# A change to a kernel

A Trainium2 kernel in raw Bass. Each change is traced through the code before it is run; then its result is given, and at the end why.

## The inputs

From the reference program:

~~~python
D_MODEL = 1024
BATCH = 1
SEQ = 512
DEPTH = 2
DEC_BATCH = 8
DEC_SEQ = 4
PAST_LEN = 2048
PAGE_SIZE = 128
HG_HEADS = 4
HG_DK = 128
HG_DV = 128
HG_CHUNK = 64
DA_HEADS = 4
DA_DK = 64
DA_DV = 2 * DA_DK
Q_BLOCK = 128
ROPE_THETA = 500000.0
ROT_DIM = DA_DK // 4
N_GROUPS = 4
EXPERTS_PER_GROUP = 4
N_EXPERTS = N_GROUPS * EXPERTS_PER_GROUP
TOP_K_IN_GROUP = 2
EXPERT_FF = D_MODEL // 2
NORM_EPS = 1e-6
NEG = -1e30
F_MIN = 1e-30
HG_OUT = HG_HEADS * HG_DV
DA_OUT = DA_HEADS * DA_DV
MIX_WIDTH = HG_OUT + DA_OUT
_W = [HG_HEADS * HG_DK, HG_HEADS * HG_DK, HG_HEADS * HG_DV, HG_HEADS * HG_DV,
      DA_HEADS * 2 * DA_DK, DA_HEADS * 2 * DA_DK, DA_HEADS * DA_DV]
IN_SPLITS = [int(v) for v in np.cumsum(_W)[:-1]]
IN_WIDTH = int(sum(_W))
kernel_name = "hymba_hgrn2_diffattn_hmoe_step"
_drawn_inputs = setup_inputs
def setup_inputs(seed: int = 0) -> dict:
    key = jax.random.key(seed)
    ks = jax.random.split(key, 24)
    f32 = jnp.float32
    n_pages = PAST_LEN // PAGE_SIZE
    n_used = DEC_BATCH * n_pages
    n_pool = n_used + n_used // 4
    def nrm(k, shape, s):
        return jax.random.normal(k, shape, f32) * s
    page_table = jax.random.permutation(ks[5], n_pool)[:n_used].reshape(DEC_BATCH, n_pages).astype(jnp.int32)
    return {
        "x_prompt": nrm(ks[0], (BATCH, SEQ, D_MODEL), 1.0),
        "x_sample": nrm(ks[1], (DEC_BATCH, DEC_SEQ, D_MODEL), 1.0),
        "cache_k": nrm(ks[2], (DEPTH, n_pool, PAGE_SIZE, DA_HEADS, 2 * DA_DK), 1.0),
        "cache_v": nrm(ks[3], (DEPTH, n_pool, PAGE_SIZE, DA_HEADS, DA_DV), 1.0),
        "state_hgrn": nrm(ks[4], (DEPTH, DEC_BATCH, HG_HEADS, HG_DK, HG_DV), 0.5),
        "page_table": page_table,
        "attn_norm_w": 1.0 + nrm(ks[6], (DEPTH, D_MODEL), 0.02),
        "w_in": nrm(ks[7], (DEPTH, D_MODEL, IN_WIDTH), D_MODEL ** -0.5),
        "hgrn_lb": nrm(ks[8], (DEPTH, HG_HEADS * HG_DK), 0.5),
        "hgrn_norm_w": 1.0 + nrm(ks[9], (DEPTH, HG_DV), 0.02),
        "diff_lambda": nrm(ks[10], (DEPTH, 4, DA_DK), 0.1),
        "diff_norm_w": 1.0 + nrm(ks[11], (DEPTH, DA_DV), 0.02),
        "w_o": nrm(ks[12], (DEPTH, MIX_WIDTH, D_MODEL), MIX_WIDTH ** -0.5),
        "ffn_norm_w": 1.0 + nrm(ks[13], (DEPTH, D_MODEL), 0.02),
        "w_r1": nrm(ks[14], (DEPTH, D_MODEL, N_GROUPS), D_MODEL ** -0.5),
        "b_r1": nrm(ks[15], (DEPTH, N_GROUPS), 0.01),
        "w_r2": nrm(ks[16], (DEPTH, D_MODEL, N_EXPERTS), D_MODEL ** -0.5),
        "b_r2": nrm(ks[17], (DEPTH, N_EXPERTS), 0.01),
        "w_gate": nrm(ks[18], (DEPTH, N_EXPERTS, D_MODEL, EXPERT_FF), D_MODEL ** -0.5),
        "w_up": nrm(ks[19], (DEPTH, N_EXPERTS, D_MODEL, EXPERT_FF), D_MODEL ** -0.5),
        "w_down": nrm(ks[20], (DEPTH, N_EXPERTS, EXPERT_FF, D_MODEL), EXPERT_FF ** -0.5),
        "final_norm_w": 1.0 + nrm(ks[21], (D_MODEL,), 0.02),
    }
def setup_inputs(seed=0):
    import zlib
    import numpy as np
    out = dict(_drawn_inputs(seed))
    spreads = {}
    factors = {'hgrn_norm_w': 2.831, 'b_r1': 3.037, 'b_r2': 7.903, 'final_norm_w': 2.739}
    for name, (base, spread) in spreads.items():
        noise = np.random.default_rng([zlib.crc32(name.encode()), seed]).standard_normal(out[name].shape)
        drawn = base * np.exp(spread * noise) if base else spread * noise
        out[name] = jnp.asarray(drawn.astype(out[name].dtype))
    for name, factor in factors.items():
        out[name] = (out[name] * factor).astype(out[name].dtype)
    return out
~~~

## The kernel

This version passes the check below. Parts that the changes do not touch are left out, as marked.

~~~python
import math
from contextlib import ExitStack
import concourse.bass as bass
from concourse import mybir
import numpy as np
ALU = mybir.AluOpType
ACT = mybir.ActivationFunctionType
F32 = mybir.dt.float32
U32 = mybir.dt.uint32
I32 = mybir.dt.int32
AX = mybir.AxisListType.X
L, D, S, DB, DT = 2, 1024, 512, 8, 4
H, DK, HD = 4, 64, 128
PAST, PAGE = 2048, 128
NPG = PAST // PAGE
P = 128
NS = DB * DT
TOK = S + NS
PT = S // P
NT = PT + 1
# ... lines 21 to 23 left out
C = 16
NB = S // C
EPS = 1e-6
NEG = -1e30
# ... lines 28 to 31 left out
HALF = TOK // 2
# ... lines 33 to 40 left out
def constants():
# ... lines 42 to 44 left out
    for i in range(PT):
        pos[:, i] = np.arange(P) + i * P
    pos[:NS, PT] = PAST + np.arange(NS) % DT
# ... lines 48 to 57 stand in the diff
        "ident": (p == f), "cmask": np.where(f <= p, 0.0, NEG), "ones": np.ones((P, P)),
        "tri": (p < f), "iota": np.broadcast_to(f, (P, P)),
        "cos": np.concatenate([cos, cos], -1).reshape(P, -1),
# ... lines 61 to 74 left out
    return np.concatenate([np.asarray(a, np.float32) for a in blocks.values()], 1), at
# ... lines 76 to 84 left out
def weight_plan():
# ... lines 86 to 92 left out
    where, count = {}, [0] * 6
    for what, l, j, slot in plan:
        count[slot] += 1
        where[(what, l, j)] = (slot, count[slot])
    return plan, where
SPLITS = (4, 5, 6, 1, 2, 0, 3)
def build(nc, t_in, t_out):
    cst_np, at = constants()
    items = hgrn_items()
    plan, where = weight_plan()
    ctx = ExitStack()
    with ctx:
        def sb(name, n, dt=F32):
            return ctx.enter_context(nc.sbuf_tensor(name, [P, n], dt))
        def sem(name):
            return ctx.enter_context(nc.semaphore(name))
        bank = [ctx.enter_context(nc.psum_tensor(f"bank{i}", [P, 512], F32)) for i in range(8)]
        hid_a = sb("hid", NT * D)
        xT_a = sb("xT", DC * TOK)
        w_a = sb("wslots", 4 * 4096)
        h_a = sb("hgrn", 5 * H * TOK)
        t_a = sb("heads", 2 * H * S + NT * W5)
# ... lines 115 to 118 left out
        oT = xT
# ... lines 120 to 122 left out
        ident, ones, iota = con("ident"), con("ones"), con("iota")
        cosT = con("cos").rearrange("p (i n) -> p i n", i=NT)
        sinT = con("sin").rearrange("p (i n) -> p i n", i=NT)
        smask = con("smask").rearrange("p (b n) -> p b n", b=DB)
        def wslot(s):
            return w_a[:, 4096 * s:4096 * (s + 1)] if s < 4 else h_a[:, 4096 * (s - 4):4096 * (s - 3)]
# ... lines 129 to 136 stand in the diff
            return a[:, h, 0:S].rearrange("p (b c) -> p b c", c=C)
        qT = t_a[:, 0:2048].rearrange("p (h n) -> p h n", h=H)
        kT = t_a[:, 2048:4096].rearrange("p (h n) -> p h n", h=H)
        vtok = t_a[:, 4096:4096 + NT * W5].rearrange("p (i n) -> p i n", i=NT)
# ... lines 141 to 148 left out
        pv_ = [m_a[:, 1024 + 512 * i:1536 + 512 * i] for i in range(2)]
        Fq = m_a[:, 2048:2560]
        khat = m_a[:, 2560:3072]
        itok = m_a[:, 3072:3584]
        ktok_m = [m_a[:, 3584 + 512 * i:4096 + 512 * i] for i in range(2)]
# ... lines 154 to 162 stand in the diff
        smk = [t_a[0:NS, 3072 + 512 * i:3584 + 512 * i] for i in range(2)]
        xe = [t_a[:, 1024 * i:1024 * (i + 1)] for i in range(2)]
        xeT = [t_a[:, 2048 + 1024 * i:3072 + 1024 * i].rearrange("p (c n) -> p c n", c=DC) for i in range(2)]
# ... lines 166 to 172 left out
        used = [0]
# ... lines 174 to 178 left out
        def small(name, shape, dt=F32):
            n = int(np.prod(shape))
            a = smalls[:, used[0]:used[0] + n]
            used[0] += n
# ... lines 183 to 189 stand in the diff
        lbr = small("lb_raw", (L, H))
        lbe = small("lb_exp", (L, H))
        lb = small("lb", (L, H))
# ... lines 193 to 197 left out
        nlam = small("minus_lambda", (L,))
# ... lines 199 to 206 left out
        mx = small("row_max", (2, 2))
        rl = small("row_inv", (2, 2))
# ... lines 209 to 219 stand in the diff
        sP = shaped(m_a[:, 2944:3072], (H, DB, DT))
        sK = shaped(m_a[:, 3072:3200], (H, DB, DT))
        sA = shaped(m_a[:, 3200:3328], (H, DB, DT))
# ... lines 223 to 249 left out
        y_d = nc.dram_tensor("y_scratch", [YROWS + 1, D], F32, kind="Internal").ap()
        par = sem("params_loaded")
# ... lines 252 to 258 stand in the diff
        tp_ps, tp_ok, roped, qk_ps, qk_ok = (sem(x) for x in ("tok_proj_psum", "tok_proj_ready", "roped", "qk_t_psum", "qk_t_ready"))
        st_k = [sem(f"k_stored{i}") for i in range(3)]
        st_v = sem("v_stored")
        fp_ps, fp_ok, fk_ok = sem("feat_proj_psum"), sem("feat_proj_ready"), sem("gates_ready")
# ... lines 263 to 271 stand in the diff
        sh_t, sh_m, sh_ps, sh_s, sh_bcp, sh_p = (
            sem(x) for x in ("sh_t_psum", "sh_masked", "sh_psum", "sh_state", "sh_band_psum", "sh_prod"))
        sh_in = [sem(f"sh_state_in{i}") for i in range(2)]
        sh_st = [sem(f"sh_stored{i}") for i in range(2)]
        nsq, nps, nrt, o_ok = (sem(x) for x in ("n_squares", "n_sums_psum", "n_roots", "o_ready"))
        wo_ps, wo_add = sem("wo_psum"), sem("wo_added")
        lg_ps, lg_ok, rexp, msk_ok, pos_ps, psel_ok, sel_ok, id_ps, id_ok, rk_ok = (
            sem(x) for x in ("logits_psum", "logits_ready", "route_exps", "masks_ready", "slots_psum", "slots_ready", "sel_ready", "ids_psum", "ids_ready", "rows_ready"))
        xe_in = [sem(f"xe_gathered{i}") for i in range(2)]
        xe_ps, xe_ok, gu_ps, si_ok, hg_ok, ht_ps, ht_ok, y_ps, y_ok = (
            sem(x) for x in ("xe_t_psum", "xe_t_ready", "gate_up_psum", "silu_ready", "h_ready", "h_t_psum", "h_t_ready", "y_psum", "y_ready"))
        y_st = [sem(f"y_stored{i}") for i in range(2)]
        yg_in = [sem(f"y_gathered{i}") for i in range(3)]
        xw, xg, xv, xp, xa = ([sem(f"extra_{w}{l}") for l in range(L)] for w in ("weights", "gathered", "dve", "pe", "act"))
        passed = sem("extra_waits_passed")
        zero_st = sem("zero_row_stored")
# ... lines 288 to 294 stand in the diff
                return (tp_ps, 15 * l + NT * (j + 1)) if j < 3 else (fp_ps, 32 * l + 8 * (j - 2))
            if what == "out":
                return wo_ps, 10 * l + NT * (j + 1)
            if what == "down":
                return y_ps, 2 * (NE * l + j) + 2
            return gu_ps, 2 * (NE * l + j) + (1 if what == "gate" else 2)
# ... lines 301 to 312 left out
        def _(sp):
            with nc.allow_non_contiguous_dma(reason="small parameter columns"):
                sp.dma_start(cst[:, :], t_in["constants"]).then_inc(par, 16)
                for i in range(NT):
                    src = t_in["x_prompt"][0, tok(i), :] if i < PT else t_in["x_sample"].rearrange("b t d -> (b t) d")
                    sp.dma_start(hid[0:rows(i), i, :], src).then_inc(xl[i], 16)
                def load_w(n):
# ... lines 320 to 324 left out
                    if what == "in":
                        src = t_in["w_in"][l, :, SPLITS[j] * W5:(SPLITS[j] + 1) * W5]
                    elif what == "out":
                        src = t_in["w_o"][l, :, j * W5:(j + 1) * W5]
                    else:
                        src = t_in["w_" + what][l, j]
# ... lines 331 to 344 left out
                sp.dma_start(brt[:, :, 0:NG], t_in["b_r1"].rearrange("(o l) n -> o l n", o=1).to_broadcast([P, L, NG])).then_inc(par, 16)
                sp.dma_start(brt[:, :, NG:], t_in["b_r2"].rearrange("(o l) n -> o l n", o=1).to_broadcast([P, L, NE])).then_inc(par, 16)
                sp.dma_start(ptab[0:1, :], t_in["page_table"].rearrange("(o b) j -> o (b j)", o=1)).then_inc(par, 16)
                for n in range(1, 4):
                    load_w(n)
                sp.wait_ge(par, 16 * (NPAR + 1))
                per = len(plan) // L
# ... lines 352 to 373 stand in the diff
                            sp.wait_ge(o_ok, 6 * (l + 1))
                        load_w(l * per + 9 + q)
                    def extra(t):
                        e = sp.value_load(exi[0:1, bass.ds(t, 1)], min_val=0, max_val=NE - 1)
                        for slot, what, ch in ((2, "gate", DC), (3, "up", DC), (4, "down", 4)):
                            sp.dma_start(wslot(slot).rearrange("p (c n) -> p c n", c=ch),
                                         t_in["w_" + what][l, bass.ds(e, 1)].rearrange("o (c p) n -> p (o c) n", p=P)).then_inc(xw[l], 16)
# ... lines 381 to 386 left out
        def _(pe):
            mm, tr = nc.tensor.matmul, nc.tensor.transpose
# ... lines 389 to 464 left out
            def page_turn(l, s):
                g = l * DB * NPG + s
                pe.wait_ge(kl[s % NK], 16 * (l * (DB * NPG // NK) + s // NK + 1))
                if g >= 2:
                    pe.wait_ge(kt_ok, g - 1)
# ... lines 470 to 523 stand in the diff
                if kind == "prep":
                    if hh >= 1:
                        pe.wait_ge(hclose, hh)
# ... lines 527 to 529 left out
                elif kind == "band":
                    g = C * hh + n
# ... lines 532 to 538 stand in the diff
                    for i in range(PT):
                        x = tr(bank[6][:, i * P:(i + 1) * P], khat[:, i * P:(i + 1) * P], ident)
                    x.then_inc(hkt, 1)
                elif kind == "round":
                    if n == 0:
                        pe.wait_ge(hkt_ok, hh + 1)
                    else:
                        pe.wait_ge(hS, NB * hh + 4 * n)
                    for k in range(4):
# ... lines 548 to 554 left out
                        if k == 1:
                            pe.wait_ge(hU, 2 * ((NB // 4) * hh + n) + 1)
                    if n >= 1:
                        inter(l, h, n - 1)
                elif kind == "close":
                    inter(l, h, NB // 4 - 1)
# ... lines 561 to 568 stand in the diff
                    pe.wait_ge(hS, NB * hh + b)
                    x = mm(bank[7][:, b * C:(b + 1) * C], sring[b % 8], Fq[:, b * C:(b + 1) * C], start=True, stop=True)
                x.then_inc(hO, 1)
            def hgrn_sample(l):
                pe.wait_ge(hclose, (l + 1) * H)
# ... lines 574 to 582 left out
                for b in range(DB):
                    B = l * DB + b
# ... lines 585 to 654 left out
            for l in range(L):
# ... lines 656 to 684 left out
                pe.wait_ge(od_ok, PT * (l + 1))
                pe.wait_ge(pa_od, 16 * (l + 1))
                pe.wait_ge(pa_exp, 16 * (l + 1))
# ... lines 688 to 705 stand in the diff
                    feature_sums(l, n)
                pe.wait_ge(o_ok, 6 * (l + 1))
# ... lines 708 to 786 left out
        def _(act):
            A = nc.scalar.activation
            steps = [0]
            def link(ins):
                steps[0] += 1
                ins.then_inc(ac, 1)
                act.wait_ge(ac, steps[0])
# ... lines 794 to 807 left out
            for l in range(L):
                norm_roots(2 * l)
                for n in range(15):
# ... lines 811 to 813 left out
                    if s < 2:
                        if n >= 3:
                            act.wait_ge(qk_ps, 10 * l + n - 2)
                        if l or n >= 8:
                            per = [sum(1 for x in range(5, 10) if x % 3 == k) for k in range(3)]
                            done = per[n % 3] * l + sum(1 for x in range(5, n) if x % 3 == n % 3)
                            if done:
                                act.wait_ge(st_k[n % 3], 16 * done)
                        dst = qkt[n % 3][0:r, :]
                    else:
                        dst = vtok[0:r, i, :]
                    A(dst, bank[2 + n % 2][0:r, :], ACT.Copy).then_inc(tp_ok, 1)
                for g in range(32):
# ... lines 827 to 829 left out
                    src = bank[6 + g % 2][:, 0:HALF]
# ... lines 831 to 840 left out
                for v in range(16 + 3):
                    if v < 16:
# ... lines 843 to 847 left out
                        for c in range(2):
                            x = A(e_p[u % 2][c][:, 0:w], bank[c + 2 * (u % 2)][:, 0:w], ACT.Exp,
                                  bias=mx[:, u % 2, c:c + 1], accum_out=ls[:, u % 2, c:c + 1])
                        x.then_inc(pa_exp, 1)
                    if 2 <= v < 18:
# ... lines 853 to 857 left out
                        A(aT[u % 2][:, 0:w], bank[4 + u % 2][:, 0:w], ACT.Copy).then_inc(pa_ate, 1)
                act.wait_ge(od_sq, l + 1)
                A(rt16[:, :, :], ssq16[:, :, :], ACT.Sqrt, bias=con("eps"), scale=1.0 / HD).then_inc(od_rt, 1)
# ... lines 861 to 876 stand in the diff
                    act.wait_ge(nps, g + 1)
                    if n >= 2:
                        act.wait_ge(o_ok, g - 1)
                    A(ev[n % 2][:, 0:w], bank[6 + n % 2][:, 0:w], ACT.Sqrt, bias=con("eps"), scale=1.0 / HD).then_inc(nrt, 1)
                norm_roots(2 * l + 1)
                act.wait_ge(lg_ok, NT * (l + 1) + l + 1)
                A(r4[:, 0], r4[:, 0], ACT.Exp).then_inc(rexp, 1)
# ... lines 884 to 917 left out
        def _(dve):
            V = nc.vector
            made = {}
            def link(ins, signal=dv):
                made[signal.name] = made.get(signal.name, 0) + 1
                ins.then_inc(signal, 1)
                dve.wait_ge(signal, made[signal.name])
# ... lines 925 to 941 left out
            def norm(m):
                for i in range(NT):
                    norm_tile(m, i)
                    if i >= 1:
# ... lines 946 to 952 stand in the diff
            for l in range(L):
                link(V.tensor_tensor(lbe[:, l], lbr[:, l], lbt[:, 0], ALU.subtract))
# ... lines 955 to 982 left out
            def qk_out(l, n):
# ... lines 984 to 986 left out
                src = bank[4 + n % 2][:, :].rearrange("p (h n) -> p h n", h=H)[:, :, 0:r]
                if n < NT:
                    dst = qT[:, :, tok(i)] if i < PT else qTs[:, :, :]
                    link(V.tensor_scalar(dst, src, DK ** -0.5, None, ALU.mult), qk_ok)
                else:
                    dst = kT[:, :, tok(i)] if i < PT else kTs[:, :, :]
                    link(V.tensor_copy(dst, src), qk_ok)
            def hgrn(l, item):
                kind, h, n = item
                hh = l * H + h
                E0 = blk(k_h, h)
                if kind == "prep":
                    dve.wait_ge(hi_t, hh + 1)
                    link(V.tensor_copy(itok, bank[6][:, :]), hi_ok)
                    band_prod(l, h, 0)
                elif kind == "band":
                    if n + 1 < C:
                        band_prod(l, h, n + 1)
                    w = C - n
                    dve.wait_ge(hbc, C * hh + n + 1)
                    src = bank[5][:, 0:NB * w].rearrange("p (b c) -> p b c", c=w)
                    o = oT[:, h, 0:S].rearrange("p (b c) -> p b c", c=C)
                    if n == 0:
                        link(V.tensor_tensor(o, src, blk(i_h, h), ALU.mult), hacc)
                    else:
                        t = tmp[:, 0:NB * w].rearrange("p (b c) -> p b c", c=w)
                        x = V.tensor_tensor(t, src, blk(i_h, h)[:, :, 0:w], ALU.mult)
                        link(x, hacc)
                        dve.wait_ge(hacc, C * hh + n + 1)
# ... lines 1016 to 1042 left out
            def band_prod(l, h, n):
                hh = l * H + h
                g = C * hh + n
                dve.wait_ge(hE, g + 1)
                if n >= 2:
                    dve.wait_ge(hbc, g - 1)
# ... lines 1049 to 1087 stand in the diff
                link(V.tensor_copy(sF[:, :, :, 0], f[:, :, :, 0]))
                for t in range(1, DT):
                    link(V.tensor_tensor(sF[:, :, :, t], sF[:, :, :, t - 1], f[:, :, :, t], ALU.mult))
                at_ = 0
                for d in range(DT):
                    src = k if d == 0 else sE[:, H * (d % 2):H * (d % 2) + H]
# ... lines 1094 to 1098 left out
                    dst = pv_[0][:, at_:at_ + H * DB * w].rearrange("p (h b t) -> p h b t", h=H, t=w)
# ... lines 1100 to 1112 left out
                for d in range(DT):
                    w = DT - d
                    src = bank[2][:, at_:at_ + H * DB * w].rearrange("p (h b t) -> p h b t", h=H, t=w)
# ... lines 1116 to 1121 left out
                for b in range(DB):
                    B = l * DB + b
# ... lines 1124 to 1128 left out
                    link(V.tensor_scalar(smk[b % 2], sktok, con("batch", NS)[:, b:b + 1], None, ALU.mult), sh_m)
# ... lines 1130 to 1259 left out
            for l in range(L):
                norm(2 * l)
                for n in range(15):
                    if n < 10:
# ... lines 1264 to 1273 stand in the diff
                    V.tensor_scalar(k_h[:, h, :], k_h[:, h, :], omlb[:, l, h:h + 1], None, ALU.mult)
                    link(V.tensor_scalar(f_h[:, h, :], f_h[:, h, :], F_MIN, None, ALU.max), fk_ok)
# ... lines 1276 to 1308 left out
                for i in range(PT):
                    o = od[:, i, :].rearrange("p (h n) -> p h n", h=H)
                    link(V.tensor_tensor(o, o, rt16[:, i, :].unsqueeze(2).to_broadcast([P, H, HD]), ALU.mult), od_n)
                for i in range(PT):
# ... lines 1313 to 1323 stand in the diff
                feature_norms(l)
                for n in range(10):
# ... lines 1326 to 1403 left out
        def _(pool):
            G = nc.gpsimd
            made = {}
            def link(ins, signal=pl):
                made[signal.name] = made.get(signal.name, 0) + 1
                ins.then_inc(signal, 1)
                pool.wait_ge(signal, made[signal.name])
            def hgrn(l, h):
                hh = l * H + h
# ... lines 1413 to 1419 left out
                for d in range(C):
                    g = C * hh + d
                    src = k if d == 0 else ev[d % 2].rearrange("p (b c) -> p b c", c=C)
# ... lines 1423 to 1441 left out
            for l in range(L):
                for n in range(5, 10):
# ... lines 1444 to 1446 left out
                    dst = (t_out["k_prompt"][l, 0, tok(i)] if i < PT else t_out["k_sample"][l].rearrange("b t h n -> (b t) h n"))
                    G.dma_start(dst.rearrange("t h n -> t (h n)"), qkt[n % 3][0:r, :]).then_inc(st_k[n % 3], 16)
                for i in range(NT):
                    r = rows(i)
                    pool.wait_ge(tp_ok, 15 * l + 10 + i + 1)
                    dst = (t_out["v_prompt"][l, 0, tok(i)] if i < PT else t_out["v_sample"][l].rearrange("b t h n -> (b t) h n"))
                    G.dma_start(dst.rearrange("t h n -> t (h n)"), vtok[0:r, i, :]).then_inc(st_v, 16)
                if l:
# ... lines 1455 to 1461 stand in the diff
                        pool.wait_ge(sh_s, B - 1)
                    G.dma_start(s0[b % 2], t_in["state_hgrn"][l, b].rearrange("h k v -> k h v")).then_inc(sh_in[b % 2], 16)
                    if b >= 1:
                        pool.wait_ge(sh_s, B)
# ... lines 1466 to 1525 left out
def kernel(**inputs):
# ... lines 1527 to 1529 left out
    arrays, t_in, t_out = {}, {}, {}
# ... lines 1531 to 1533 left out
        t_in[name] = nc.dram_tensor(f"in_{name}", a.shape, mybir.dt.from_np(a.dtype), kind="ExternalInput").ap()
    c = constants()[0]
    arrays["in_constants"] = c
    t_in["constants"] = nc.dram_tensor("in_constants", c.shape, F32, kind="ExternalInput").ap()
    for name, shape in _OUTS.items():
        t_out[name] = nc.dram_tensor(f"out_{name}", shape, F32, kind="ExternalOutput").ap()
# ... lines 1540 to 1542 left out
~~~

## The check

Each version is built for the chip and then run in the instruction-level simulator with its race detector on. The run must end, and the outputs must be finite and agree with the reference within bounds. A version can fail by a data race, a semaphore race, a deadlock, NaN or inf, wrong values, a read of memory that it has not written, or a refusal by the build. The simulator fills memory that was never written with NaN and refuses most reads of bytes that still belong to an earlier tile.

## Change 1, to the kernel above

~~~diff
--- before.py
+++ after.py
@@ -48,10 +48,9 @@
     inv = (np.float32(THETA) ** (-np.arange(0, ROT, 2, dtype=np.float32) / np.float32(ROT))).astype(np.float32)
     ang = (pos[:, :, None] * inv[None, None, :]).astype(np.float32)
     cos, sin = np.cos(ang).astype(np.float32), np.sin(ang).astype(np.float32)
-    smask = np.full((P, DB, 2 * H, DT), NEG, np.float32)
-    for b in range(DB):
-        for t in range(DT):
-            smask[b * DT:b * DT + t + 1, b, :, t] = 0.0
+    row, key = np.arange(P)[:, None, None] % DT, np.arange(NS)[None, None, :]
+    batch = np.arange(DB)[None, :, None]
+    smask = np.where((key // DT == batch) & (key % DT <= row), 0.0, NEG)
     valid = np.ones((P, NT), np.float32)
     valid[NS:, PT] = 0.0
     blocks = {
@@ -129,8 +128,8 @@
         def weights(key, chunks):
             return wslot(where[key][0]).rearrange("p (c n) -> p c n", c=chunks)
         kpage = [w_a[:, 512 * s:512 * (s + 1)].rearrange("p (h n) -> p h n", h=H) for s in range(8)]
-        vpage = [w_a[:, 512 * s:512 * (s + 1)].rearrange("p (h n) -> p h n", h=H) for s in range(8, 32)]
-        NK, NV = len(kpage), len(vpage)
+        vquad = [w_a[:, 4096 + 2048 * v:6144 + 2048 * v].rearrange("p (j h n) -> p j h n", j=4, h=H) for v in range(5)]
+        NK, NV = len(kpage), len(vquad)
         hv = h_a[:, :].rearrange("p (k h n) -> p k h n", k=5, h=H)
         f_h, k_h, q_h, i_h, g_h = (hv[:, k] for k in range(5))
         def blk(a, h):
@@ -154,9 +153,9 @@
         sring = [m_a[:, 4608 + 128 * i:4736 + 128 * i] for i in range(8)]
         tmp = m_a[:, 5632:6144]
         f15 = m_a[:, 6144:6176]
-        ktb = [t_a[:, 512 * i:512 * (i + 1)].rearrange("p (h n) -> p h n", h=H) for i in range(2)]
-        sc = t_a[:, 1024:1024 + 544].rearrange("p (j n) -> p j n", n=32)
-        pb = [t_a[:, 1568 + 544 * i:2112 + 544 * i].rearrange("p (j n) -> p j n", n=32) for i in range(2)]
+        ktb = [a.rearrange("p (j h n) -> p j h n", j=4, h=H) for a in (w_a[:, 14336:16384], t_a[:, 0:2048])]
+        scr = [t_a[:, 2048 + 512 * i:2560 + 512 * i] for i in range(6)]
+        ptq = [t_a[:, 5120 + 512 * i:5632 + 512 * i].rearrange("p (j n) -> p j n", j=4) for i in range(2)]
         s0 = [t_a[:, 512 * i:512 * (i + 1)].rearrange("p (h n) -> p h n", h=H) for i in range(2)]
         s1 = [t_a[:, 1024 + 512 * i:1536 + 512 * i].rearrange("p (h n) -> p h n", h=H) for i in range(2)]
         sitok, sktok = t_a[0:NS, 2048:2560], t_a[0:NS, 2560:3072]
@@ -183,7 +182,7 @@
             return shaped(a if dt == F32 else a.bitcast(dt), shape)
         qTs = small("qTs", (H, NS))
         kTs = small("kTs", (H, NS))
-        qblk = small("qblk", (DB, H, 2, DT))
+        qz = [small(f"q_padded{i}", (H, 32)) for i in range(2)]
         nw = small("norm_cols", (2 * L, DC))
         hnw = small("hgrn_norm_col", (L,))
         dnw = small("diff_norm_col", (L,))
@@ -209,11 +208,14 @@
         ls = small("row_sum", (2, 2))
         ssq16 = small("od_ssq", (PT, H))
         rt16 = small("od_root", (PT, H))
-        smx = small("sample_max", (32,))
-        smr = small("sample_row_max", (1,))
-        sdg = small("sample_diag", (32,))
-        ssum = small("sample_sum", (32,))
-        sinv = small("sample_inv", (32,))
+        scn = [small(f"new_scores{i}", (NS,)) for i in range(2)]
+        mx5 = small("sample_maxes", (5,))
+        smx = small("sample_max", (1,))
+        nmx = small("sample_minus_max", (2,))
+        ls5 = small("sample_sums", (2, 5))
+        sinv = small("sample_inv", (1,))
+        sl = small("sample_sum", (1,))
+        on = small("sample_o_rows", (HD,))
         so = small("sample_o", (H, 2, DT))
         sF = shaped(m_a[:, 2560:2688], (H, DB, DT))
         sE = shaped(m_a[:, 2688:2944], (2 * H, DB, DT))
@@ -252,7 +254,7 @@
         xl = [sem(f"x_loaded{i}") for i in range(NT)]
         wl = [sem(f"w_loaded{i}") for i in range(6)]
         kl = [sem(f"k_loaded{i}") for i in range(NK)]
-        vl = [sem(f"v_pair_loaded{i}") for i in range(NV // 2)]
+        vl = [sem(f"v_quad_loaded{i}") for i in range(NV)]
         prep_a, prep_v, prep_ok = sem("lb_exps"), sem("prep_steps"), sem("params_ready")
         dv, ac, pl = sem("dve_steps"), sem("act_steps"), sem("pool_steps")
         rt_ok, xn_ok, xt_ps, xt_ok, xn_st = (sem(x) for x in ("root_ready", "xn_ready", "xt_in_psum", "xt_ready", "xn_stored"))
@@ -263,9 +265,9 @@
         pa_qk, pa_max, pa_exp, pa_comb, pa_at, pa_ate, pa_pv, pa_od = (
             sem(x) for x in ("p_scores", "p_max", "p_exp", "p_mixed", "p_t_psum", "p_t_ready", "p_o_psum", "p_o_ready"))
         od_sq, od_rt, od_n, od_t, od_ok = (sem(x) for x in ("od_sums", "od_roots", "od_normed", "od_t_psum", "od_t_ready"))
-        kt_ps, kt_ok, pg_qk, sc_out, pg_pv = (sem(x) for x in ("page_t_psum", "page_t_ready", "page_scores", "scores_out", "page_values"))
-        s_new, s_mx, s_mt, s_dg, s_mb, s_sub, s_exp, s_sum, s_l, s_o = (
-            sem(x) for x in ("s_scores_all", "s_max", "s_max_t", "s_diag", "s_max_b", "s_minus", "s_exp", "s_sum", "s_sum_b", "s_o_ready"))
+        kt_ps, kt_ok, qz_ok, sq_ps, sq_ok, s_neg, s_exp, pt_ps, pt_ok, pv_ps, s_on = (
+            sem(x) for x in ("page_t_psum", "page_t_ready", "s_queries", "s_scores_psum", "s_scores_ready", "s_minus_max",
+                             "s_exp", "s_p_t_psum", "s_p_t_ready", "s_values_psum", "s_o_rows"))
         hi_t, hi_ok, hE, hP, hbc, hacc = (sem(x) for x in ("i_t_psum", "i_t_ready", "h_keys", "h_prod", "h_band_psum", "h_band_added"))
         hF, hkt, hkt_ok, hU, hS, hO, hclose, s_stored = (
             sem(x) for x in ("h_decay", "h_kt_psum", "h_kt_ready", "h_update_psum", "h_state", "h_inter_psum", "h_closed", "s_stored"))
@@ -288,7 +290,10 @@
         moe_add, out_ok, out_st = sem("moe_added"), sem("out_ready"), sem("out_stored")
         fw_in = sem("final_w_loaded")
         NPAR = 13
-        SLOTS = DB * NPG + NPG - 1
+        NQ = DB * NPG // 4
+        SLOTS = DB * NPG + 12
+        def qn(g):
+            return 5 * (g // 4) + g % 4
         def used(key):
             what, l, j = key
             if what == "in":
@@ -352,22 +357,25 @@
                 for l in range(L):
                     for j in range(4 if l == 0 else 0, 7):
                         load_w(l * per + j)
-                    for p in range(DB * NPG):
-                        g = l * DB * NPG + p
+                    sp.wait_ge(*used(("in", l, 6)))
+                    def load_page(p, dst, cache, done):
                         page = sp.value_load(ptab[0:1, p:p + 1], min_val=0, max_val=t_in["cache_k"].shape[1] - 1)
-                        if p == 0:
-                            sp.wait_ge(*used(("in", l, 6)))
-                        if p >= NK:
-                            sp.wait_ge(kt_ps, g - NK + 1)
-                        sp.dma_start(kpage[p % NK].rearrange("p h n -> p (h n)"),
-                                     t_in["cache_k"][l, bass.ds(page, 1)].rearrange("o p h n -> (o p) (h n)")).then_inc(kl[p % NK], 16)
-                        if p >= NV:
-                            sp.wait_ge(pg_pv, g - NV + 1)
-                        sp.dma_start(vpage[p % NV].rearrange("p h n -> p (h n)"),
-                                     t_in["cache_v"][l, bass.ds(page, 1)].rearrange("o p h n -> (o p) (h n)")).then_inc(vl[p % NV // 2], 16)
+                        sp.dma_start(dst.rearrange("p h n -> p (h n)"),
+                                     cache[l, bass.ds(page, 1)].rearrange("o p h n -> (o p) (h n)")).then_inc(done, 16)
+                    for g in range(NQ + 1):
+                        for p in range(4 * g, min(4 * g + 4, DB * NPG)):
+                            if p >= NK:
+                                sp.wait_ge(kt_ps, l * DB * NPG + p - NK + 1)
+                            load_page(p, kpage[p % NK], t_in["cache_k"], kl[p % NK])
+                        if g:
+                            v = l * NQ + g - 1
+                            if g - 1 >= NV:
+                                sp.wait_ge(pv_ps, qn(v - NV) + 1)
+                            for j in range(4):
+                                load_page(4 * (g - 1) + j, vquad[v % NV][:, j], t_in["cache_v"], vl[v % NV])
                     sp.wait_ge(kt_ps, (l + 1) * DB * NPG)
                     load_w(l * per + 7)
-                    sp.wait_ge(pg_pv, (l + 1) * DB * NPG)
+                    sp.wait_ge(pv_ps, (l + 1) * 5 * DB)
                     load_w(l * per + 8)
                     for q in range(3 * NE):
                         if q == 2:
@@ -470,54 +478,56 @@
                 for h in range(H):
                     x = tr(bank[s % 2][:, h * P:(h + 1) * P], kpage[s % NK][:, h, :], ident)
                 x.then_inc(kt_ps, 1)
-            def page_scores(l, s):
-                g, b, j = l * DB * NPG + s, s // NPG, s % NPG
+            def quad_scores(l, g):
+                G_ = l * NQ + g
+                Q = qn(G_)
+                pe.wait_ge(kt_ok, 4 * G_ + 4)
+                pe.wait_ge(qz_ok, G_ // 4 + 1)
+                if Q >= 2:
+                    pe.wait_ge(sq_ok, Q - 1)
+                for h in range(H):
+                    x = mm(bank[2 + Q % 2][32 * h:32 * h + 32, :], qz[g // 4 % 2][:, h, :], ktb[g % 2][:, :, h, :], start=True, stop=True)
+                x.then_inc(sq_ps, 1)
+            def new_scores(l, b):
+                Q = 5 * (l * DB + b) + 4
+                pe.wait_ge(sq_ok, Q - 1)
+                for h in range(H):
+                    x = mm(bank[2 + Q % 2][32 * h:32 * h + 32, 0:NS], qz[b % 2][:, h, :], kTs[:, h, :], start=True, stop=True)
+                x.then_inc(sq_ps, 1)
+            def turn_p(l, b, q):
                 B = l * DB + b
-                pe.wait_ge(kt_ok, g + 1)
-                if j == 0 and B >= 1:
-                    pe.wait_ge(sc_out, B)
-                for h in range(H):
-                    x = mm(bank[2][:, j * 32 + h * 8:j * 32 + h * 8 + 8], ktb[s % 2][:, h, :],
-                           qblk[:, b, h].rearrange("p c t -> p (c t)"), start=True, stop=True)
-                x.then_inc(pg_qk, 1)
-                if j == NPG - 1:
-                    if B >= 1:
-                        pe.wait_ge(s_o, B)
+                pe.wait_ge(s_exp, 5 * B + q + 1)
+                if 6 * B + q:
+                    pe.wait_ge(pt_ok, 6 * B + q)
+                if q < 4:
+                    for j in range(4):
+                        x = tr(bank[4][:, j * P:(j + 1) * P], scr[(4 * B + q) % 6][:, j * P:(j + 1) * P], ident)
+                else:
+                    x = tr(bank[4][0:NS, 0:P], scn[b % 2], ident)
+                x.then_inc(pt_ps, 1)
+            def quad_values(l, b, q):
+                B = l * DB + b
+                pe.wait_ge(pt_ok, 6 * B + q + 1)
+                if q == 0 and B:
+                    pe.wait_ge(s_on, B)
+                par = (5 * B + q) % 2
+                if q < 4:
+                    v = l * NQ + 4 * b + q
+                    pe.wait_ge(vl[v % NV], 64 * (v // NV + 1))
+                    for j in range(4):
+                        for h in range(H):
+                            x = mm(bank[5][32 * h:32 * h + 32, 0:HD], ptq[par][:, j, 32 * h:32 * h + 32], vquad[v % NV][:, j, h, :],
+                                   start=(q == 0 and j == 0), stop=False)
+                else:
                     for h in range(H):
-                        o = bank[4][0:NS, h * 8:h * 8 + 8]
-                        mm(o, ident[0:NS, 0:NS], smask[0:NS, b, h * 8:h * 8 + 8], start=True, stop=False)
-                        x = mm(o, kTs[:, h, :], qblk[:, b, h].rearrange("p c t -> p (c t)"), start=False, stop=True)
-                    x.then_inc(s_new, 1)
-            def page_values(l, b, j):
-                B, g = l * DB + b, (l * DB + b) * NPG + j
-                if j == 0:
-                    pe.wait_ge(s_exp, B + 1)
-                    if B >= 1:
-                        pe.wait_ge(s_o, B)
-                k = P if j < NPG else NS
-                p = b * NPG + j
-                if j < NPG and j % 2 == 0:
-                    k_ = p % NV // 2
-                    pe.wait_ge(vl[k_], 32 * (sum(1 for x in range(DB * NPG // 2) if x % (NV // 2) == k_) * l + p // NV + 1))
-                for h in range(H):
-                    v = vpage[p % NV][:, h, :] if j < NPG else vtok[0:NS, PT, h * HD:(h + 1) * HD]
-                    x = mm(bank[3][:, h * 8:h * 8 + 8], v, pb[b % 2][0:k, j, h * 8:h * 8 + 8],
-                           start=(j == 0 and h == 0), stop=(j == NPG), skip_group_check=True)
-                if j < NPG:
-                    x.then_inc(pg_pv, 1)
-                else:
-                    x.then_inc(s_l, 1)
-            def batch_step(l, b, k):
+                        x = mm(bank[5][32 * h:32 * h + 32, 0:HD], ptq[par][0:NS, 0, 32 * h:32 * h + 32],
+                               vtok[0:NS, PT, h * HD:(h + 1) * HD], start=False, stop=True)
+                x.then_inc(pv_ps, 1)
+            def turn_o(l, b):
                 B = l * DB + b
-                if k == 0:
-                    pe.wait_ge(s_mx, B + 1)
-                    tr(bank[4][0:32, 0:P], smx, ident).then_inc(s_mt, 1)
-                elif k == 1:
-                    pe.wait_ge(s_dg, B + 1)
-                    mm(bank[4][:, 0:32], ones[0:32, :], sdg[0:32, :], start=True, stop=True).then_inc(s_mb, 1)
-                elif k == 3:
-                    pe.wait_ge(s_sum, B + 1)
-                    mm(bank[4][:, 0:32], ones, ssum, start=True, stop=True).then_inc(s_mb, 1)
+                pe.wait_ge(s_on, B + 1)
+                pe.wait_ge(pt_ok, 6 * B + 5)
+                tr(bank[4][:, 0:P], on, ident).then_inc(pt_ps, 1)
             def hgrn(l, item):
                 kind, h, n = item
                 hh = l * H + h
@@ -532,7 +542,7 @@
                     pe.wait_ge(hP, g + 1)
                     if g >= 1:
                         pe.wait_ge(hacc, g)
-                    mm(bank[5][:, 0:NB * (C - n)], ones, pv_[n % 2][:, 0:NB * (C - n)], start=True, stop=True).then_inc(hbc, 1)
+                    mm(bank[7][:, 0:NB * (C - n)], ones, pv_[n % 2][:, 0:NB * (C - n)], start=True, stop=True).then_inc(hbc, 1)
                 elif kind == "keys":
                     pe.wait_ge(hi_ok, hh + 1)
                     pe.wait_ge(hE, C * hh + C)
@@ -561,8 +571,8 @@
             def inter(l, h, n):
                 hh = l * H + h
                 pe.wait_ge(hF, hh + 1)
-                if n == 0 and hh >= 1:
-                    pe.wait_ge(hclose, hh)
+                if n == 0:
+                    pe.wait_ge(hacc, C * (hh + 1))
                 for b in range(4 * n, 4 * n + 4):
                     if b == 0:
                         continue
@@ -688,18 +698,21 @@
                 for s in range(SLOTS):
                     if s < DB * NPG:
                         page_turn(l, s)
-                    if 1 <= s <= DB * NPG:
-                        page_scores(l, s - 1)
-                    b, k = (s - 1) // NPG - 1, (s - 1) % NPG
-                    if 0 <= b < DB:
-                        if k < 4:
-                            batch_step(l, b, k)
-                        for j in range(2 * (k - 4), 2 * (k - 4) + 2):
-                            if k >= 4 and j <= NPG:
-                                page_values(l, b, j)
+                    if s % 4 == 0 and 1 <= s // 4 <= NQ:
+                        quad_scores(l, s // 4 - 1)
+                        if s % NPG == 0:
+                            new_scores(l, s // NPG - 1)
+                    b, k = s // NPG - 1, s % NPG
+                    if b >= 0:
+                        if 3 <= k < 8:
+                            turn_p(l, b, k - 3)
+                        if 4 <= k < 9:
+                            quad_values(l, b, k - 4)
+                        if k == 10:
+                            turn_o(l, b)
                     if s < len(items):
                         hgrn(l, items[s])
-                pe.wait_ge(s_o, DB * (l + 1))
+                pe.wait_ge(pt_ok, 6 * DB * (l + 1))
                 hgrn_sample(l)
                 pe.wait_ge(hclose, (l + 1) * H)
                 for n in range(6):
@@ -861,16 +874,18 @@
                 act.wait_ge(od_t, PT * (l + 1))
                 for s in range(SLOTS):
                     if s < DB * NPG:
-                        g = l * DB * NPG + s
-                        act.wait_ge(kt_ps, g + 1)
-                        if s >= 2:
-                            act.wait_ge(pg_qk, g - 1)
-                        A(ktb[s % 2].rearrange("p h n -> p (h n)"), bank[s % 2][:, :], ACT.Copy).then_inc(kt_ok, 1)
-                    b, k = (s - 1) // NPG - 1, (s - 1) % NPG
-                    if 0 <= b < DB and k == 2:
-                        act.wait_ge(s_sub, l * DB + b + 1)
-                        x = pb[b % 2].rearrange("p j n -> p (j n)")
-                        A(x, x, ACT.Exp).then_inc(s_exp, 1)
+                        G_ = l * NQ + s // 4
+                        act.wait_ge(kt_ps, l * DB * NPG + s + 1)
+                        if G_ >= 2:
+                            act.wait_ge(sq_ps, qn(G_ - 2) + 1)
+                        A(ktb[s // 4 % 2][:, s % 4].rearrange("p h n -> p (h n)"), bank[s % 2][:, :], ACT.Copy).then_inc(kt_ok, 1)
+                    b, k = s // NPG - 1, s % NPG
+                    if b >= 0 and 1 <= k < 4:
+                        B = l * DB + b
+                        act.wait_ge(s_neg, B + 1)
+                        for q in range(2 * (k - 1), min(2 * k, 5)):
+                            x = scr[(4 * B + q) % 6] if q < 4 else scn[b % 2]
+                            A(x, x, ACT.Exp, bias=nmx[:, b % 2:b % 2 + 1], accum_out=ls5[:, b % 2, q:q + 1]).then_inc(s_exp, 1)
                 for n in range(6):
                     g = 6 * l + n
                     w = S if n < 4 else H * NS
@@ -946,7 +961,8 @@
                         norm_out(m, i - 1)
                 norm_out(m, NT - 1)
             link(V.memset(ssq[:, :], 1.0))
-            V.memset(qblk[:, :, :, :, :].rearrange("p a b c d -> p (a b c d)"), 0.0)
+            for i in range(2):
+                V.memset(qz[i], 0.0)
             V.memset(lg[:, :, :].rearrange("p a b -> p (a b)"), 0.0)
             dve.wait_ge(par, 16 * (NPAR + 1))
             link(V.tensor_tensor(lbt[:, 0], lbr[:, 0], lbr[:, 1], ALU.max))
@@ -1049,39 +1065,52 @@
                 w = C - n
                 e = blk(k_h, h) if n == 0 else ev[n % 2].rearrange("p (b c) -> p b c", c=C)[:, :, n:C]
                 link(V.tensor_tensor(pv_[n % 2][:, 0:NB * w].rearrange("p (b c) -> p b c", c=w), e, blk(q_h, h)[:, :, n:C], ALU.mult), hP)
-            def softmax_step(l, b, k):
+            def queries(l, b):
+                if b >= 2:
+                    dve.wait_ge(sq_ps, 5 * (l * DB + b - 1))
+                for c in range(2):
+                    a, z = 64 * c, 64 * (c + 1)
+                    x = V.tensor_copy(qz[b % 2][a:z, :, DT * c:DT * (c + 1)], qTs[a:z, :, b * DT:(b + 1) * DT])
+                link(x, qz_ok)
+            def scores_out(l, g):
+                G_ = l * NQ + g
+                dve.wait_ge(sq_ps, qn(G_) + 1)
+                if G_ >= 6:
+                    dve.wait_ge(pt_ps, 6 * ((G_ - 6) // 4) + (G_ - 6) % 4 + 1)
+                link(V.tensor_scalar(scr[G_ % 6], bank[2 + qn(G_) % 2][:, :], 1.0, None, ALU.mult, ALU.max,
+                                     accum_out=mx5[:, g % 4:g % 4 + 1]), sq_ok)
+            def new_out(l, b):
                 B = l * DB + b
-                if k == 0:
-                    dve.wait_ge(pg_qk, NPG * (B + 1))
-                    dve.wait_ge(s_new, B + 1)
-                    V.tensor_copy(sc[0:NS, NPG, :], bank[4][0:NS, 0:32])
-                    link(V.tensor_copy(sc[:, 0:NPG, :], bank[2][:, :].rearrange("p (j n) -> p j n", n=32)))
-                    link(V.tensor_reduce(smx[:, :], sc[:, :, :].rearrange("p j n -> p n j"), AX, ALU.max))
-                    sc_done(B)
-                elif k == 1:
-                    dve.wait_ge(s_mt, B + 1)
-                    link(V.tensor_reduce(smr[0:32, :], bank[4][0:32, 0:P], AX, ALU.max))
-                    link(V.tensor_scalar(sdg[0:32, :], ident[0:32, 0:32], smr[0:32, 0:1], None, ALU.mult), s_dg)
-                elif k == 2:
-                    dve.wait_ge(s_mb, 2 * B + 1)
-                    if b >= 2:
-                        dve.wait_ge(s_l, B - 1)
-                    link(V.tensor_copy(ssum[:, :], bank[4][:, 0:32]))
-                    link(V.tensor_tensor(pb[b % 2], sc, ssum[:, :].unsqueeze(1).to_broadcast([P, NPG + 1, 32]), ALU.subtract), s_sub)
-                elif k == 3:
-                    dve.wait_ge(s_exp, B + 1)
-                    link(V.tensor_reduce(ssum[:, :], pb[b % 2].rearrange("p j n -> p n j"), AX, ALU.add), s_sum)
-                elif k == 4:
-                    dve.wait_ge(s_mb, 2 * B + 2)
-                    link(V.reciprocal(sinv[:, :], bank[4][:, 0:32]))
-                elif k == 13:
-                    dve.wait_ge(s_l, B + 1)
-                    link(V.tensor_tensor(so.rearrange("p h c t -> p (h c t)"), bank[3][:, 0:32], sinv[:, :], ALU.mult))
-                    link(V.scalar_tensor_tensor(oT[:, H:2 * H, S + b * DT:S + (b + 1) * DT], so[:, :, 1, :], nlam[:, l:l + 1], so[:, :, 0, :],
-                                           ALU.mult, ALU.add), s_o)
-            def sc_done(B):
-                link(V.tensor_copy(smr[:, :], smx[:, 0:1]), sc_out)
-                link(V.tensor_copy(sdg[:, 0:1], smx[:, 0:1]), s_mx)
+                dve.wait_ge(sq_ps, 5 * B + 5)
+                if b >= 2:
+                    dve.wait_ge(pt_ps, 6 * (B - 2) + 5)
+                link(V.tensor_tensor(scn[b % 2], bank[2 + (5 * B + 4) % 2][:, 0:NS], smask[:, b, :], ALU.add), sq_ok)
+                link(V.tensor_reduce(mx5[:, 4:5], scn[b % 2], AX, ALU.max))
+                link(V.tensor_reduce(smx, mx5, AX, ALU.max))
+                link(V.tensor_scalar(nmx[:, b % 2:b % 2 + 1], smx, -1.0, None, ALU.mult), s_neg)
+            def p_out(l, b, q):
+                B = l * DB + b
+                dve.wait_ge(pt_ps, 6 * B + q + 1)
+                n = 5 * B + q
+                if n >= 2:
+                    dve.wait_ge(pv_ps, n - 1)
+                if q < 4:
+                    link(V.tensor_copy(ptq[n % 2], bank[4][:, :].rearrange("p (j n) -> p j n", j=4)), pt_ok)
+                else:
+                    link(V.tensor_copy(ptq[n % 2][0:NS, 0, :], bank[4][0:NS, 0:P]), pt_ok)
+            def o_rows(l, b):
+                B = l * DB + b
+                dve.wait_ge(s_exp, 5 * B + 5)
+                link(V.tensor_reduce(sl, ls5[:, b % 2, :], AX, ALU.add))
+                link(V.reciprocal(sinv, sl))
+                dve.wait_ge(pv_ps, 5 * B + 5)
+                link(V.tensor_scalar(on, bank[5][:, 0:HD], sinv, None, ALU.mult), s_on)
+            def o_out(l, b):
+                B = l * DB + b
+                dve.wait_ge(pt_ps, 6 * B + 6)
+                link(V.tensor_copy(so.rearrange("p h c t -> p h (c t)"), bank[4][:, 0:P].rearrange("p (h r) -> p h r", h=H)[:, :, 0:2 * DT]))
+                link(V.scalar_tensor_tensor(oT[:, H:2 * H, S + b * DT:S + (b + 1) * DT], so[:, :, 1, :], nlam[:, l:l + 1], so[:, :, 0, :],
+                                            ALU.mult, ALU.add), pt_ok)
             def hgrn_sample(l):
                 sv = [a[:, :, S:TOK].rearrange("p h (b t) -> p h b t", t=DT) for a in (f_h, k_h, q_h, i_h)]
                 f, k, q, i_ = sv
@@ -1264,10 +1293,6 @@
                         rope(l, n)
                     if 1 <= n <= 10:
                         qk_out(l, n - 1)
-                for c in range(2):
-                    for b in range(DB):
-                        x = V.tensor_copy(qblk[64 * c:64 * (c + 1), b, :, c, :], qTs[64 * c:64 * (c + 1), :, b * DT:(b + 1) * DT])
-                link(x)
                 dve.wait_ge(fp_ok, 32 * l + 8)
                 for h in range(H):
                     link(V.tensor_scalar(f_h[:, h, :], f_h[:, h, :], omlb[:, l, h:h + 1], lb[:, l, h:h + 1], ALU.mult, ALU.add))
@@ -1313,11 +1338,22 @@
                     dve.wait_ge(od_t, PT * l + i + 1)
                     link(V.tensor_scalar(oT[:, H:2 * H, tok(i)], bank[4 + i % 2][:, :].rearrange("p (h n) -> p h n", h=H),
                                     dnw[:, l:l + 1], None, ALU.mult), od_ok)
-                link(V.memset(sc[:, NPG, :], NEG))
+                queries(l, 0)
                 for s in range(SLOTS):
-                    b, k = (s - 1) // NPG - 1, (s - 1) % NPG
-                    if 0 <= b < DB:
-                        softmax_step(l, b, k)
+                    if s % 4 == 0 and 1 <= s // 4 <= NQ:
+                        scores_out(l, s // 4 - 1)
+                        if s % NPG == 0:
+                            new_out(l, s // NPG - 1)
+                    b, k = s // NPG - 1, s % NPG
+                    if k == 8 and b + 2 < DB:
+                        queries(l, b + 2)
+                    if b >= 0:
+                        if 3 <= k < 8:
+                            p_out(l, b, k - 3)
+                        if k == 9:
+                            o_rows(l, b)
+                        if k == 10:
+                            o_out(l, b)
                     if s < len(items):
                         hgrn(l, items[s])
                 hgrn_sample(l)
@@ -1455,7 +1491,7 @@
                     pool.wait_ge(od_ok, PT * (l + 1))
                 for h in range(H):
                     hgrn(l, h)
-                pool.wait_ge(s_o, DB * (l + 1))
+                pool.wait_ge(pt_ok, 6 * DB * (l + 1))
                 for b in range(DB):
                     B = l * DB + b
                     if b >= 2:
~~~

### Trace

Step 1. The hunks, in order.
- constants: `smask` becomes (P, DB, NS), still 256 columns.
- Views of `w_a`: `vpage` becomes `vquad`, 5 slots of 2048.
- `ktb` becomes 4-page buffers (`w_a[:, 14336:16384]`, `t_a[:, 0:2048]`). New `scr` is t_a 2048..5120 and new `ptq` is t_a 5120..6144.
- smalls: `qblk` becomes `qz`; the softmax scratch is replaced by `scn`, `mx5`, `nmx`, `ls5`, `on` and others.
- Semaphores: `vl` per quad; `pg_*`, `s_*`, `sc_out` replaced by `sq_*`, `pt_*`, `pv_ps`, `s_on`, `qz_ok`, `s_neg`.
- `NQ`, `SLOTS` = 140, `qn`.
- SP: page loading regrouped by quads.
- PE: scores on banks 2/3, transposes on bank 4, values on bank 5.
- PE hgrn: the band matmul moves from bank[5] to bank[7]; `inter` waits `hacc` in place of `hclose`.
- PE, ACT and DVE slot loops rewritten; `qblk` fill removed; Pool's wait after its hgrn heads becomes `pt_ok`.

Step 2. Mask and queries. Row p is 32h + 4c + t, so `np.arange(P) % DT` gives t, and key//4 == batch with key%4 <= t is the causal rule. Rows 8..31 of each head come from zero columns of `qz`, set by `V.memset(qz[i], 0.0)`, so their scores are 0 and their sums are positive. `queries(l, b+2)` runs at k == 8, starting with b = -1, so batch 1 is built at s = 8. For b = 2 the wait is `sq_ps` >= 5*(B-1) = 5, which means all of batch 0. Nothing wrong here.

Step 3. Scores. `qn`: g = 0..3 gives 0..3, g = 4 gives 5, and number 4 is the new-key score. Bank 2 + Q%2: PE at Q waits `sq_ok` >= Q-1, the release of Q-2. `new_scores` for b = 0 is Q = 4 and waits 3, which covers Q = 2. ACT writes ktb[g%2] after `sq_ps` >= qn(G-2)+1. Outputs `[32*h:32*h+32, :]` are 512 fp32, one bank, at column tiles 0/32/64/96, which the Trainium skill's TensorE page admits. These counts agree.

Step 4. Loads. vquad v: `pv_ps` >= qn(v-5)+1. Quad 5 (batch 1, q 1) goes into slot 0 after pv_ps >= 1, the first quad's values. `vl[v % NV]` reaches 64*(v//5+1), four DMAs of 16, and the full count is waited for. w_a ranges 0..4096, 4096..14336 and 14336..16384 are disjoint. Weight 8 waits pv_ps (l+1)*40. This closes on `sp.wait_ge(pv_ps, (l + 1) * 5 * DB)`.

Step 5. Transposes of p and o. pt_ps and pt_ok advance 6 per batch. `turn_p` waits pt_ok >= 6B+q, so bank 4 was evacuated. `turn_o` waits 6B+5 and `o_out` makes the sixth increment. PE turn_p for q = 0 of batch 1 waits 6, given by `o_out` of batch 0 at k = 10. The order holds. Exponentials: ACT at k = 1..3 takes q = 0,1 / 2,3 / 4 and waits `s_neg` B+1, made at s%16 == 0 by `new_out`. No cycle appears.

Step 6. scr and ptq against `vtok`. `vtok` is t_a 4096..6656. scr[4], scr[5] and ptq cover vtok rows 0..3, while vtok[PT] at 6144..6656 is kept. Those rows are also read by `G.dma_start(dst..., vtok[0:r, i, :]).then_inc(st_v, 16)`. Does DVE's first write of scr[4], at quad 4, follow st_v? The old sc and pb ended at 2656, below vtok, so the old code had no need here. No printed wait names `st_v`, and the Pool lines between the store loop and `pool.wait_ge(od_ok` hold none. The DVE, PE and ACT attention lines are partly left out, so this stays a possible race only.

Step 7. The moved band. PE now issues `mm(bank[7][:, 0:NB * (C - n)], ones, pv_[n % 2]...).then_inc(hbc, 1)`. Who reads it? DVE `hgrn`, kind "band", waits `hbc` >= C*hh + n + 1 and then takes `src = bank[5][:, 0:NB * w]`. That line stands in the passing kernel, and no hunk covers it: the nearest DVE hunks are around 946 and 1049, and the reader lies between them. So after the change the producer is bank 7 and the consumer is still bank 5.

Step 8. What bank 5 holds. At the first bands of layer 0 it has what prompt attention left there, for example the od transposes read by `bank[4 + i % 2]`. Those are finite numbers, but not the band sums. `link(V.tensor_tensor(o, src, blk(i_h, h), ALU.mult), hacc)` then writes garbage into oT. Wrong values are therefore certain if the run reaches the comparison.

Step 9. Is the read also unordered with a write? Bank 5 is the target of `quad_values` from s = 20: batch b, q at s = 16(b+1) + 4 + q, writing all 128 partitions x 128 columns. PE at slot s waits for `pt_ok` >= 6B+q+1, made by `p_out(l, b, q)` at DVE slot s-1. In DVE slot s-1 `p_out` comes before `hgrn(l, items[s])`, so that increment does not cover the hgrn read of the same slot. For q = 0 the extra wait is `s_on` >= B, which is older still.

PE's other waits in slot s before the values (among them `kt_ok`, `vl`, `turn_p`'s pt_ok) also do not depend on DVE's hgrn of slot s-1. The `hacc` wait that would cover it sits in PE's own band item, after `quad_values` in the slot.

Step 10. An example. `hgrn_items` is left out, but there are 16 bands for each of 4 heads plus prep, keys, rounds and close, within 140 slots, against 40 value slots in windows of five. If a head takes 23 items in the order of the kinds, head 1's bands occupy s = 24..39. At slot 35 DVE does p_out(batch 1, q 0), then reads bank 5 for a band. At slot 36 PE starts `quad_values(l, 1, 0)` into bank 5 as soon as that p_out and the other operands are ready. A DVE read and a TensorE write of one bank and quadrant then have nothing between them. The skill's PSUM page names this as a collision that hardware does not arbitrate.

Step 11. The rest of that hunk. `inter` at n == 0 waits `hacc` C*(hh+1), so all bands were evaluated before bank 7 is reused, and "prep" waits `hclose` hh before the next head. This confirms that bank 7 was meant to hold the bands and that the reader was left behind.

Step 12. The smalls tensor grows by 83 fp32 columns; its size is on left-out lines and is not judged.

Step 13. Weighing. The stale reader gives wrong values for certain, but those show only at the comparison after the run. The same line makes an unordered access between DVE's band read and PE's `quad_values` in bank 5, which the race detector should meet inside layer 0. The unseen `st_v` ordering would fall under the same letter. The forecast is a data race on bank 5, with wrong values as the runner-up.

Verdict before the run: it fails with a data race (chance of passing: 3 in 100).

### Result

The version failed with a data race.

~~~text
RaceCondition: Single-core race (core 0)
WRITE(heads) without proper synchronization with prior op READ(heads) that updates v_stored to 48, but this WRITE only waited on v_stored >= 0. The prior op is SDMA packets on SWDGE queue 0 (qPoolDynamic) engines 0,1,2,3,4,5,6,7,8,9,10,11,12,13,14,15 (#8 on engine 0).
Prior Instruction I-26181 :  PL DMACopy wait:S[tok_proj_ready]>=13 out=[dt.float32@out_v_prompt_set+131072:[[512, 128], [1, 512]]] in=[dt.float32@heads_set+5120:[[6656, 128], [1, 512]]] queue=qPoolDynamic mode=Copy oob_is_err=True cce_op=AluOpType.bypass single_packet=False ant_dge_precooked=False  update:S[v_stored]+=16
Current Instruction I-20568 : DVE TensorCopy wait:S[s_p_t_psum]>=1 out=[dt.float32@heads_set+5120:[[6656, 128], [1, 512]]] in=[dt.float32@bank4_set:[[512, 128], [1, 512]]]  update:S[s_p_t_ready]++1
~~~

## Trying a fix

Step 6 found it: `v_stored` 48 is layer 0's third store, reading `vtok` row 2 at heads 5120, where DVE's first `p_out` writes `ptq[0]`. DVE must await all `NT` stores before any `scr` or `ptq` write. Step 7's stale `bank[5]` reader is mended too.

~~~diff
--- before.py
+++ after.py
@@ -1021,5 +1021,5 @@
                     w = C - n
                     dve.wait_ge(hbc, C * hh + n + 1)
-                    src = bank[5][:, 0:NB * w].rearrange("p (b c) -> p b c", c=w)
+                    src = bank[7][:, 0:NB * w].rearrange("p (b c) -> p b c", c=w)
                     o = oT[:, h, 0:S].rearrange("p (b c) -> p b c", c=C)
                     if n == 0:
@@ -1339,4 +1339,5 @@
                     link(V.tensor_scalar(oT[:, H:2 * H, tok(i)], bank[4 + i % 2][:, :].rearrange("p (h n) -> p h n", h=H),
                                     dnw[:, l:l + 1], None, ALU.mult), od_ok)
+                dve.wait_ge(st_v, 16 * NT * (l + 1))
                 queries(l, 0)
                 for s in range(SLOTS):
~~~

Five stores a layer give 80, then 160, all issued by Pool before it needs the slot loop, so the wait cannot close a cycle. It precedes every `scr` and `ptq` write. The band reader now follows its producer, and `hacc` releases bank 7 to `inter`. The remaining risk is a left-out use of bank 5 by the hgrn rounds, or a further hidden fault; a pass is the likelier outcome. Chance of passing: 77 in 100.

The patched version passed the check.

The run confirms that the patched version passes in the simulator; it was not run on a chip. The wait cures the race. "before any `scr` or `ptq` write" asks too much: `scr[0]` to `scr[3]` end at 4096, below `vtok`. In layer 0 the wait could stand before the first `p_out`, at s = 19. In layer 1 `scr[G_ % 6]` starts at `scr[2]`, so `scr[4]` is written at s = 12 and the wait must stand before that. The patch also orders the DVE work of the slots before these after the stores, which the race does not need. The `bank[7]` hunk was not tested alone.

## Why change 1 failed

The rule comes from the message: a write over the source of a DMA must be ordered after that DMA's read, here by a wait on its completion semaphore `v_stored`. The Trainium skill's DMA page says that only the full completion count shows that a transfer has ended. Before the change no wait was needed here, because the attention scratch lay wholly below `vtok`. On a chip, a store that is late enough would write attention scores or their exponentials into `out_v_prompt`. How often that occurs is not run.

The trace in hindsight. The forecast was right. It was reached mainly by another cause: step 13 put "a data race on bank 5" first, while the run met the `st_v` pair. Step 6 held the real overlap, but closed it as "a possible race only". It rested on left-out attention lines, and it asked about `scr[4]`, first written at s = 20 in layer 0, while `ptq[0]` is written there at s = 19.

Step 13's "the race detector should meet" bank 5 is not run, since the check stopped earlier. Step 10 rested on a guessed order of 23 items per head. That count is too low: `inter(l, h, NB // 4 - 1)` at the close points to `NB // 4` = 8 rounds, which with prep, 16 bands, keys and close likely makes 27, and slot 35 is then still a band of head 1. The stale `bank[5]` reader of steps 7 and 8 is a second fault by the code, which no run showed alone; the patched version reads `bank[7]`.

To carry over. When a change moves scratch over a buffer that a DMA reads, compute both column ranges and find, for every layer, what orders the first overlapping write after that DMA's read, such as a wait on its full completion count, made by the writer itself or by an engine that the writer waits for.
